# A change to a kernel

A Trainium2 kernel in raw Bass. Each change is traced through the code before it is run; then its result is given, and at the end why.

## The inputs

From the reference program:

~~~python
D_MODEL = 1024
BATCH = 1
SEQ = 256
DEPTH = 1
PLE_DIM = 256
N_DIFF_HEADS = 8
DIFF_HEAD_DIM = 64
DIFF_V_DIM = 2 * DIFF_HEAD_DIM
N_RET_HEADS = 4
RET_KEY_DIM = 128
RET_VAL_DIM = 2 * RET_KEY_DIM
D_FF = 4 * D_MODEL
Q_BLOCK = 128
RET_CHUNK = 128
EPS = 1e-6
DIFF_QK_W = N_DIFF_HEADS * 2 * DIFF_HEAD_DIM
DIFF_V_W = N_DIFF_HEADS * DIFF_V_DIM
RET_QK_W = N_RET_HEADS * RET_KEY_DIM
RET_V_W = N_RET_HEADS * RET_VAL_DIM
IN_SPLITS = (DIFF_QK_W, DIFF_QK_W, DIFF_V_W,
             RET_QK_W, RET_QK_W, RET_V_W, RET_V_W,
             D_MODEL, D_MODEL)
D_IN = sum(IN_SPLITS)
D_MIX = D_MODEL
MLA_HEADS = 8
MLA_NOPE = 64
MLA_ROPE = 32
MLA_V = 64
MLA_Q_RANK = 384
MLA_KV_RANK = 256
ROPE_BASE = 10000.0
MOBA_HEADS = 8
MOBA_HEAD_DIM = 64
MOBA_BLOCK = 256
MOBA_TOPK = 3
D_FF_2 = 2816
FFN_RES = 0.5
NEG_INF = -1e30
IN_SPLITS_2 = (MLA_Q_RANK, MLA_KV_RANK, MLA_ROPE,
             MOBA_HEADS * MOBA_HEAD_DIM, MOBA_HEADS * MOBA_HEAD_DIM, MOBA_HEADS * MOBA_HEAD_DIM)
def setup_inputs(seed=0):
    out = dict(first_inputs(seed))
    for name, value in second_inputs(seed + 1).items():
        if name != "x":
            out[name + "_2"] = value
    return out
def setup_inputs(seed=0):
    import zlib
    import numpy as np
    out = dict(_drawn_inputs(seed))
    spreads = {}
    factors = {'g_mix': 2.747,
     'lam_k1': 4.012,
     'lam_q2': 4.191,
     'g_diff_sub': 6.138,
     'g_ret_sub': 8.0,
     'g_mlp': 3.106,
     'g_ple': 200.0,
     'ffn1_norm_2': 6.52,
     'mix_norm_2': 6.453,
     'mla_q_norm_2': 8.0,
     'mla_kv_norm_2': 8.0,
     'ffn2_norm_2': 7.572,
     'final_norm_2': 20.45}
    for name, (base, spread) in spreads.items():
        noise = np.random.default_rng([zlib.crc32(name.encode()), seed]).standard_normal(out[name].shape)
        drawn = base * np.exp(spread * noise) if base else spread * noise
        out[name] = __import__('jax').numpy.asarray(drawn.astype(out[name].dtype))
    for name, factor in factors.items():
        out[name] = (out[name] * factor).astype(out[name].dtype)
    return out
~~~

## The kernel

This version passes the check below. Parts that the changes do not touch are left out, as marked.

~~~python
import math
from contextlib import ExitStack
import numpy as np
import concourse.bass as bass
from concourse import mybir
P = 128
D, TB, SEQ = 1024, 2, 256
KT = D // P
EPS = 1e-6
BIG = 1e30
RAW_SLOTS, HI_SLOTS = 6, 4
# ... lines 12 to 18 stand in the diff
LAM_INIT = 0.8 - 0.6 * math.exp(-0.3 * 0)
IN_CB = 16
FF2 = 2816
SUB = 256
MH, NOPE, ROPE, MV = 8, 64, 32, 64
QR, KVR = 384, 256
BH, BD = 8, 64
MQ = NOPE + ROPE
UNITS = [("in", 32), ("bd", 4), ("br", 4), ("out", 4), ("ff", 32), ("pl", 1), ("pg", 4),
         ("f1", 33), ("in2", 10), ("uq", 2), ("ukv", 1), ("o2", 4), ("f2", 33)]
U0, _n = {}, 0
for _name, _count in UNITS:
# ... lines 31 to 37 left out
ACC = {name: n for n, name in enumerate(["bd", "br", "out", "ff", "pg", "f1", "o2", "f2"])}
NORMS = ["mix", "mlp", "ple", "mid", "ffn1", "mix2", "ffn2", "final"]
# ... lines 40 to 84 left out
def score_maps():
# ... lines 86 to 89 left out
        if 11 <= k < 15:
            order += [("r", k - 11)]
# ... lines 92 to 105 stand in the diff
               g_mlp, w_ff1, w_ff2, g_ple, w_pg, w_pl, g_fin1, pos_d, g_ffn1, w_g1, w_u1, w_d1, g_mix2,
               w_in2, g_q, w_uq, g_kv, w_ukv, w_out2, g_ffn2, w_g2, w_u2, w_d2, g_final,
# ... lines 108 to 112 left out
    def sb(name, shape, dt=f32, where=None):
        size = (2 if dt == bf16 else 4) * int(np.prod(shape[1:]))
        if where is None:
            where = at[0]
            at[0] += -(-size // 32) * 32
        named[name] = where
        return nc.alloc_sbuf_tensor_at(name, shape, dt, offset=where)
# ... lines 120 to 124 left out
    lam_s = sb("lam_s", [P, 4])
    neglam = sb("neglam", [P, 1])
    ssy, msy, rsy = (sb(n, [P, TB * DH]) for n in ("ssy", "msy", "rsy"))
    ssr, msr, rsr = (sb(n, [P, TB * RH]) for n in ("ssr", "msr", "rsr"))
    ssc, msc, rsc = (sb(n, [P, 4]) for n in ("ssc", "msc", "rsc"))
# ... lines 130 to 136 stand in the diff
    w_hi = [sb(f"w_hi{s}", [P, UNIT], f32r) for s in range(HI_SLOTS)]
    hA = [sb(f"hA_{s}", [P, KT, SEQ], f32r) for s in ("hi", "lo")]
    hB = [sb(f"hB_{s}", [P, KT, SEQ], f32r) for s in ("hi", "lo")]
# ... lines 140 to 145 stand in the diff
    vjunk = sb("vjunk", [P, P], bf16)
    rjunk = sb("rjunk", [P, RV], bf16)
    rsm = sb("rsm", [P, 32, TB])
# ... lines 149 to 156 left out
    qaT, kaT, va, qrT, krT, vr, gr, ga, yr, sT0, sT1 = lay(
# ... lines 158 to 167 left out
    fT0, fT1, act_r, act_f, pl_s, sg, pT0, pT1, p_sb, gain_mid = lay(
# ... lines 169 to 173 left out
    (mq_tm, mk_tm, mv, mqT, mkT, cq, ckv, q_tm, k_tm, v_tm, qT, kT, pos_k, posdist, kr) = lay(
        arena, ("mq_tm", [P, TB, 512]), ("mk_tm", [P, TB, 512]), ("mv", [P, TB, 512]), ("mqT", [P, 4, SEQ]),
        ("mkT", [P, 4, SEQ]), ("cq", [P, TB, QR]), ("ckv", [P, TB, KVR + ROPE]),
        ("q_tm", [P, TB, MH, MQ]), ("k_tm", [P, TB, MH, MQ]), ("v_tm", [P, TB, MH, MV]),
        ("qT", [MQ, MH, SEQ]), ("kT", [MQ, MH, SEQ]), ("pos_k", [P, SEQ]), ("posdist", [P, 384]),
        ("kr", [P, TB, ROPE]))
# ... lines 180 to 187 left out
    bank = [ctx.enter_context(nc.psum_tensor(f"bank{i}", [P, HALF], f32)) for i in range(8)]
    acc = lambda tb, c: bank[2 * tb + c]
# ... lines 190 to 194 left out
    def sem(name):
        sems[name] = ctx.enter_context(nc.semaphore(name))
        return sems[name]
# ... lines 198 to 202 left out
    hi_ready = sem("hi_ready")
    lo_ready = sem("lo_ready")
# ... lines 205 to 219 stand in the diff
    proj_done, proj_out = sem("proj_done"), sem("proj_out")
    acc_done, acc_out = sem("acc_done"), sem("acc_out")
# ... lines 222 to 224 left out
    exp_ready = sem("exp_ready")
    comb_ready = sem("comb_ready")
# ... lines 227 to 233 stand in the diff
    csq, c_src = sem("csq"), sem("c_src")
    pos_ready, ang_ready, trig_ready = sem("pos_ready"), sem("ang_ready"), sem("trig_ready")
# ... lines 236 to 245 left out
    def _(sp):
        def load(u, pieces, turns=0):
            if u >= RAW_SLOTS:
                sp.wait_ge(unit_used, u - RAW_SLOTS + 1 + 12 * turns)
            for dst, w in pieces:
                sp.dma_start(dst, w).then_inc(raw_in[u % RAW_SLOTS], 16)
        def narrow(u, w, kt0, n, c0, cols, turns=0):
# ... lines 253 to 259 left out
        def gate_up(u, w_g, w_u, kt0, c0, turns=0):
# ... lines 261 to 281 left out
        for cb in range(IN_CB):
# ... lines 283 to 319 left out
        for n, (c0, cols) in enumerate(IN2):
# ... lines 321 to 347 left out
    def rotate(engine, link, v, out, t, cos, sin):
        half = ROPE // 2
# ... lines 350 to 354 left out
    def _(pe):
        def product(outs, h, kt, tb, u, col):
            hi, lo = (t[:, kt, tb * P:(tb + 1) * P] for t in h)
            spans = [(o, slice(col + n * HALF, col + n * HALF + o.shape[-1])) for n, o in enumerate(outs)]
# ... lines 359 to 368 stand in the diff
                    pe.wait_ge(first_lo, 4)
                elif u < 2:
                    pe.wait_ge(lo_ready, u + 1)
                todo = product(outs, h, kt0 + t, tb, u, t * cols)
                for m, (o, a, w) in enumerate(todo):
                    mm = pe.matmul(o, a, w, start=first and t == 0 and m < len(outs),
                                   stop=last and t == n - 1 and m >= len(todo) - len(outs))
            return mm
        def work_free(n, dw=0):
            if n >= 2:
                pe.wait_ge(work_out[n % 2], n // 2 + dw)
        def turn(name, blocks, dw=0):
            work_free(WB[name], dw)
            col = 0
            for blk in blocks:
                rows, cols = blk.shape[0], blk.shape[-1]
                mm = pe.transpose(work(name)[0:cols, col:col + rows], blk, ident)
                col += rows
            mm.then_inc(work_done, 1)
# ... lines 388 to 405 stand in the diff
                    middle()
            return mm
# ... lines 408 to 413 left out
        def diff_scores(h):
            for c in range(2):
                half = slice(c * DHD, (c + 1) * DHD)
                scores(("d", h, c), qaT[half], kaT[half], h)
        def apply_weights(name, a, v, cols):
# ... lines 419 to 422 left out
            pe.matmul(b[:, cols:2 * cols], a[:, 2 * P:384], v[1], start=False, stop=True).then_inc(work_done, 1)
# ... lines 424 to 440 left out
        def ret_out(h):
            pe.wait_ge(score_out, SM["r", h] + 1)
# ... lines 443 to 450 stand in the diff
        pe.wait_ge(zeros_ready, 1)
        warm_up(WARM[0])
        pe.wait_ge(ident_in, 16)
        for cb in range(IN_CB):
            u = U0["in"] + 2 * cb
            if cb >= 2:
                pe.wait_ge(proj_out, 2 * cb - 2)
# ... lines 458 to 477 stand in the diff
                        mm = products([proj(cb, tb)[:, :]], hA, 4 * j, 4, tb, u + j, HALF, j == 0, j == 1)
                        if j and tb == 0:
                            mm.then_inc(proj_done, 1)
                    mm.then_inc(unit_used, 1)
            if cb in (1, 2, 3, 4, 7, 8):
                pe.wait_ge(proj_out, 2 * cb)
# ... lines 484 to 490 stand in the diff
            if 6 <= cb < 14:
                diff_turn(cb - 6)
# ... lines 493 to 499 left out
            if cb == IN_CB - 1:
                turn_rows("ya", src, 0, (1,))
            if 11 <= cb < 15:
                ret_scores(cb - 11)
# ... lines 504 to 521 stand in the diff
                        mm.then_inc(acc_done, 1)
                    if (tb, j) in steps:
# ... lines 524 to 533 left out
        def ff_up0(u0, norm):
            narrow_block(up(0)[:, :], norm, u0, 0, HALF, lambda: src_turn(norm, 1)).then_inc(up_done, 1)
            narrow_block(up(1)[:, :], norm, u0, 1, HALF)
        def ff_turn(name, i, done, cols, di=0, blocks=range(TB)):
            for tb in blocks:
                pe.wait_ge(up_out, done - 1 + tb + 2 * di)
                turn((name, i, tb), [act_f[:, tb, j * P:(j + 1) * P] for j in range(cols // P)], di)
        def ff_up(u, name, i, steps, cols, du=0, di=0):
            for j in range(2):
                for tb in range(TB):
                    if j == 0:
                        pe.wait_ge(up_out, 2 * steps - 1 + tb + 2 * di)
                    mm = products([up(tb)[:, :]], hA, 4 * j, 4, tb, u + j, HALF, j == 0, j == 1, du)
# ... lines 547 to 555 left out
        def relu_step(i, r=0, start=False):
            v = U0["ff"] + 2 + 4 * (i - 1)
            ff_up(v, "ff", i, i, HALF, 12 * r, 3 * r)
            for j in range(2):
                for tb in range(TB):
# ... lines 561 to 564 left out
                    mm = products([acc(tb, c)[:, :] for c in range(2)], fT, 2 * j, 2, tb, v + 2 + j, D,
# ... lines 566 to 571 left out
        last = DFF // HALF - 1
        ff_turn("ff", last, 2 * (last + 1), HALF)
        def ple_product(tb):
# ... lines 575 to 577 left out
            mm = products([bank[4 + c][:, :] for c in range(2)], pT, 0, 2, tb, U0["pl"], D, True, True)
            mm.then_inc(unit_used if tb else pl_done, 1)
        ple_product(0)
        for tb in range(TB):
            turned(("ff", last, tb))
            for j in range(2):
                mm = products([acc(tb, c)[:, :] for c in range(2)], fT, 2 * j, 2, tb, u + 30 + j, D, False, j == 1)
# ... lines 585 to 651 left out
        for n, (_, cols) in enumerate(IN2):
# ... lines 653 to 678 left out
        def queries(n):
            cb = CB_UQ + n
            pe.wait_ge(proj_out, 2 * cb - 2)
            for tb in range(TB):
                turned(("cq", tb))
                mm = products([proj(cb, tb)[:, 0:QR]], cT, 0, 3, tb, U0["uq"] + n, QR, True, True)
                mm.then_inc(unit_used if tb else proj_done, 1)
        def keys_values(tb):
            pe.wait_ge(proj_out, 2 * CB_UKV)
            turned(("ckv",))
            mm = products([acc(tb, c)[:, :] for c in range(2)], [t[:, 3:5, :] for t in cT], 0, 2, tb, U0["ukv"], D,
                          True, True)
            mm.then_inc(unit_used if tb else proj_done, 1)
        def turn_heads(buf):
            for j in range(MH // 2):
                for n, (h, tb) in enumerate((h, tb) for h in (2 * j, 2 * j + 1) for tb in range(TB)):
                    mm = pe.transpose(bank[j][0:MQ, n * P:(n + 1) * P], buf[:, tb, h, :], ident)
# ... lines 696 to 705 left out
        def output(n, tb, t0=0, t1=2):
# ... lines 707 to 712 left out
        def output_step(n, tb):
            mm = output(n, tb)
# ... lines 715 to 717 left out
        for tb in range(TB):
# ... lines 719 to 730 left out
        for tb in range(TB):
# ... lines 732 to 737 left out
        for tb in range(TB):
            turn(("cat", tb, 0), [src[:, tb, k * P:(k + 1) * P] for k in range(4)])
        output(1, 1, t0=1).then_inc(unit_used, 1)
        output(2, 0)
        output(3, 0).then_inc(acc_done, 1)
        output(2, 1).then_inc(unit_used, 1)
        src_turn("ffn2", 0)
        output(3, 1).then_inc(unit_used, 1)
        gated("f2", "ffn2", DFF // HALF + FF2 // SUB)
    @block.scalar
    def _(act):
        def loads(u):
            return 32 * (u // RAW_SLOTS + (u % RAW_SLOTS > 1))
        def hi(u, turns=0):
            if u >= N_UNITS:
                return
            if u >= HI_SLOTS:
                act.wait_ge(unit_used, u - HI_SLOTS + 1 + 12 * turns)
            act.wait_ge(raw_in[u % RAW_SLOTS], loads(u) + 64 * turns)
            w = unit_width(u)
            act.activation(w_hi[u % HI_SLOTS][:, 0:w], raw[u % RAW_SLOTS][:, 0:w], ACT.Copy).then_inc(hi_ready, 1)
# ... lines 759 to 765 stand in the diff
        def squares(name, tb):
            n = SQ[name, tb]
            if name == "mix":
                for half in range(2):
                    act.wait_ge(x_in[2 * tb + half], 16)
            elif name == "ffn1":
                act.wait_ge(mid_ready, tb + 1)
            else:
                act.wait_ge(acc_out, 2 * ACC[NORM_X[name]] + tb + 1)
# ... lines 775 to 786 left out
        def proj_copy(cb):
            dst = [(qk_tm[cb % 2], 0)] * 4 + [(va, 0), (va, HALF)] + [(qk_tm[cb % 2], 0)] * 2
            dst += [(b, c) for b in (vr, gr, ga, gg) for c in (0, HALF)]
            buf, c0 = dst[cb]
# ... lines 791 to 801 left out
        def weights_copy(name, h):
            n = WB[name, h]
            act.wait_ge(work_done, n + 1)
            act.activation(aT[h % 2][:, :], work((name, h))[:, 0:384], ACT.Copy).then_inc(work_out[n % 2], 1)
        def diff_y(h):
            n = WB["v", h]
            act.wait_ge(work_done, n + 1)
            for tb in range(TB):
                y = act.activation(src[:, tb, h * P:(h + 1) * P], work(("v", h))[:, tb * P:(tb + 1) * P], ACT.Copy,
                                   scale=rsm[:, 2 * h, tb:tb + 1])
            y.then_inc(work_out[n % 2], 1)
        def ret_y(h):
            n = WB["rv", h]
            act.wait_ge(work_done, n + 1)
# ... lines 816 to 824 stand in the diff
        def first_piece(n):
            act.wait_ge(first_in[n], 16)
            u, cols = (0, slice(n * HALF, (n + 1) * HALF)) if n < 4 else (1, slice((n - 4) * 2 * HALF, (n - 3) * 2 * HALF))
            act.activation(w_hi[u][:, cols], raw[u][:, cols], ACT.Copy).then_inc(hi_ready if n in (3, 5) else first_hi, 1)
# ... lines 829 to 833 left out
        split(("mix", 1, 0))
        first_piece(4)
# ... lines 836 to 843 stand in the diff
            if 6 <= step < 14:
                weights_copy("a", step - 6)
            if k == 14:
                act.wait_ge(proj_out, 26)
                act.activation(gr[:, :, :], gr[:, :, :], ACT.Silu).then_inc(gates_ready, 1)
                act.activation(ga[:, :, 0:HALF], ga[:, :, 0:HALF], ACT.Sigmoid).then_inc(gates_ready, 1)
# ... lines 850 to 889 left out
        def step_ready(i, tb, last_unit, di=0, du=0):
# ... lines 891 to 894 left out
        def relu(i, tb, r=0):
# ... lines 896 to 916 left out
        for tb in range(TB):
# ... lines 918 to 1031 left out
        def queries_copy(n):
            for tb in range(TB):
                proj_ready(CB_UQ + n, tb, U0["uq"] + n)
                act.activation(q_tm[:, tb, 4 * n:4 * n + 4, :],
                               proj(CB_UQ + n, tb)[:, 0:QR].rearrange("p (h c) -> p h c", c=MQ), ACT.Copy,
                               scale=rsc[:, tb:tb + 1]).then_inc(proj_out, 1)
        def keys_values_copy(tb):
            proj_ready(CB_UKV, tb, U0["ukv"])
            scale = rsc[:, 2 + tb:3 + tb]
# ... lines 1041 to 1061 left out
        for tb in range(TB):
# ... lines 1063 to 1070 left out
        for tb in range(TB):
# ... lines 1072 to 1078 left out
        for tb in range(TB):
# ... lines 1080 to 1088 left out
        for tb in range(TB):
            squares("final", tb)
    @block.vector
    def _(vec):
        chain = [0]
        def link(ins):
            chain[0] += 1
            ins.then_inc(vec_step, 1)
            vec.wait_ge(vec_step, chain[0])
        def lo(u, du=0):
            if u >= N_UNITS:
                return
            vec.wait_ge(hi_ready, u + 1 + du)
            w = unit_width(u)
# ... lines 1103 to 1111 stand in the diff
        def sums_ready(name, tb):
            if tb == 0:
# ... lines 1114 to 1138 stand in the diff
            for tb, c in enumerate((slice(0, P), slice(P, 384))):
                t = vec.tensor_tensor_reduce(out=L[:, m % 4, c], in0=score(name)[:, c], in1=b[:, c], scale=-scale,
                                             scalar=3e38, op0=ALU.add, op1=ALU.min, accum_out=mn[:, m, tb:tb + 1])
# ... lines 1142 to 1157 left out
        def head_squares(name, h, buf, width, heads, sums, counter, scratch):
            n = WB[name, h]
            vec.wait_ge(work_out[n % 2], n // 2 + 1)
            for tb in range(TB):
                y = buf[:, tb, h * width:(h + 1) * width]
                k = 2 * h + tb
                if k:
                    vec.wait_ge(counter, k)
# ... lines 1166 to 1174 stand in the diff
                vec.wait_ge(hi_ready, u + 1)
            else:
# ... lines 1177 to 1188 stand in the diff
        first_piece(4)
        split(("mix", 0, 1))
        first_piece(5)
        split(("mix", 1, 1))
        lo(2)
# ... lines 1194 to 1199 stand in the diff
                                             scale=1.0, scalar=0.0, op0=ALU.mult, op1=ALU.add,
                                             accum_out=lam_s[:, n:n + 1]).then_inc(lam_prod, 1)
            if step in (1, 2, 3, 4, 7, 8):
                cb = step - 1
                dst, b0 = {0: (qaT, 0), 1: (qaT, 4), 2: (kaT, 0), 3: (kaT, 4), 6: (qrT, 0), 7: (krT, 0)}[cb]
                for tb in range(TB):
                    n = WB["qk", cb, tb]
                    vec.wait_ge(work_done, n + 1)
                    vec.tensor_copy(dst[:, b0:b0 + 4, tb * P:(tb + 1) * P],
                                    bank[6 + n % 2][:, :].rearrange("p (b t) -> p b t", t=P))\
                       .then_inc(work_out[n % 2], 1)
# ... lines 1211 to 1229 left out
            if k == 15:
                vec.wait_ge(ystd, 1)
                vec.wait_ge(gd_in, 16)
                for n in range(2 * TB):
# ... lines 1234 to 1236 left out
                    vec.scalar_tensor_tensor(out=y, in0=y, scalar=1.0 - LAM_INIT,
                                             in1=gd[:, :].unsqueeze(1).to_broadcast([P, DH // 2, P]),
                                             op0=ALU.mult, op1=ALU.mult).then_inc(src_ready, 1)
                split(("ya", 0, 0))
            lo(2 * k + 4)
        split(("ya", 0, 1))
        head_squares("rv", 3, yr, RV, RH, ssr, rsq, rjunk)
# ... lines 1244 to 1250 stand in the diff
            link(vec.tensor_tensor(y, y, r.unsqueeze(2).to_broadcast([P, RH, RV]), ALU.mult))
            vec.tensor_tensor(yr[:, tb, :], yr[:, tb, :], gr[:, tb, :], ALU.mult).then_inc(yr_src, 1)
        def gate(name, tb, g, dst):
# ... lines 1254 to 1257 left out
            t.then_inc(acc_out, 1)
        vec.wait_ge(proj_out, 2 * IN_CB)
        def mix(tb):
            gate("br", tb, gg, mix_t)
            vec.wait_ge(acc_out, 2 * ACC["br"] + tb + 1)
            for c in range(2):
                cols = slice(c * HALF, (c + 1) * HALF)
                vec.tensor_tensor(src[:, tb, cols], src[:, tb, cols], mix_t[:, tb, cols], ALU.add)\
                   .then_inc(src_ready, 1)
        vec.wait_ge(gates_ready, 2)
# ... lines 1268 to 1275 left out
        mix(0)
        lo(U0["out"])
        lo(U0["out"] + 1)
        split_rows("m", 0)
        mix(1)
# ... lines 1281 to 1291 stand in the diff
        def square(i, tb, r=0):
            vec.wait_ge(act_ready, 2 * i + tb + 1 + 6 * r)
            vec.scalar_tensor_tensor(out=act_f[:, tb, :], in0=up(tb)[:, :], scalar=0.0, in1=act_r[:, tb, :],
                                     op0=ALU.max, op1=ALU.mult).then_inc(up_out, 1)
# ... lines 1296 to 1311 left out
            for j in range(3):
                relu_step(2 + j, r)
# ... lines 1314 to 1323 stand in the diff
        def mid(tb):
            vec.wait_ge(pg_sig, tb + 1)
# ... lines 1326 to 1343 stand in the diff
        lo(U0["f1"])
        mid_norm(0)
        lo(U0["f1"] + 1)
        split_rows("ffn1", 0)
        mid(1)
# ... lines 1349 to 1352 left out
        def gated(name, norm_in, base, norm_out):
            u, n = U0[name], FF2 // SUB
            def multiply(i, tb, r=0):
                n = SQ[norm_in, tb]
                vec.wait_ge(act_ready, 2 * (base + i) + tb + 1 + 8 * r)
                vec.scalar_tensor_tensor(out=act_f[:, tb, 0:SUB], in0=up(tb)[:, SUB:2 * SUB], scalar=rs[:, n:n + 1],
                                         in1=act_r[:, tb, 0:SUB], op0=ALU.mult, op1=ALU.mult).then_inc(up_out, 1)
# ... lines 1360 to 1383 left out
            split((name, i, 1))
            lo(v + 5)
# ... lines 1386 to 1394 stand in the diff
            for tb in range(TB):
                sums_ready("f2", tb)
                for c in range(2):
                    xs = x[:, tb, c * HALF:(c + 1) * HALF]
                    a = vec.scalar_tensor_tensor(out=xs, in0=acc(tb, c)[:, :], scalar=0.5, in1=xs,
                                                 op0=ALU.mult, op1=ALU.add)
                a.then_inc(acc_out, 1)
                vec.wait_ge(gain_in, GAIN["final"])
                n = SQ["final", tb]
                vec.wait_ge(rstd_ready, n + 1)
                vec.wait_ge(acc_out, 2 * ACC["f2"] + tb + 1)
                for c in range(2):
                    cols = slice(c * HALF, (c + 1) * HALF)
                    vec.scalar_tensor_tensor(out=src[:, tb, cols], in0=x[:, tb, cols], scalar=rs[:, n:n + 1],
                                             in1=gain[:, cols], op0=ALU.mult, op1=ALU.mult).then_inc(src_ready, 1)
# ... lines 1410 to 1447 left out
        def pair_y(kind, j):
# ... lines 1449 to 1452 left out
            c0 = (2 * j + (MH if kind == "b" else 0)) * BD
# ... lines 1454 to 1468 left out
        def turned_copy(name, dst):
            n = WB[name]
            vec.wait_ge(work_done, n + 1)
            rows = dst.shape[0]
# ... lines 1473 to 1481 left out
        for tb in range(TB):
# ... lines 1483 to 1490 left out
        for tb in range(TB):
# ... lines 1492 to 1497 left out
        for tb in range(TB):
# ... lines 1499 to 1514 left out
        for tb in range(TB):
            split(("cat", tb, 1))
        lo(U0["o2"] + 1)
        for j in range(MH // 2):
            pair("l", j, j == MH // 2 - 1)
            pair_y("l", j)
            if j < 2:
                lo(U0["o2"] + 2 + j)
        for tb in range(TB):
# ... lines 1524 to 1532 stand in the diff
        gated("f2", "ffn2", DFF // HALF + FF2 // SUB, "final")
    @block.gpsimd
    def _(pool):
        chain = [0]
        def link(ins):
            chain[0] += 1
            ins.then_inc(pool_step, 1)
            pool.wait_ge(pool_step, chain[0])
        def load_gain(name, *parts):
            c0 = 0
            for g in parts:
                n = g.shape[-1]
                pool.dma_start(gain[:, c0:c0 + n], g.partition_broadcast(P)).then_inc(gain_in, 16)
                c0 += n
# ... lines 1547 to 1549 left out
        def rstd(name):
            for tb in range(TB):
                n = SQ[name, tb]
                pool.wait_ge(square_sum, n + 1)
                inverse_rms(ss[:, n:n + 1], ms[:, n:n + 1], rs[:, n:n + 1], D).then_inc(rstd_ready, 1)
        def head_bias(k, base, slope, scale):
# ... lines 1556 to 1565 stand in the diff
        pool.dma_start(gd[:, :], g_diff[0].partition_broadcast(P)).then_inc(gd_in, 16)
        pool.dma_start(decay[0][:, :], decay_d[0]).then_inc(decay_in[0], 16)
        pool.dma_start(decay[1][:, :], decay_d[1]).then_inc(decay_in[1], 16)
        rstd("mix")
        pool.wait_ge(mask_in, 16)
        for h in range(DH):
# ... lines 1572 to 1601 stand in the diff
            pool.dma_start(pos_qi[:, tb:tb + 1], pos_d[0, tb * P:(tb + 1) * P].rearrange("(p o) -> p o", o=1))\
# ... lines 1603 to 1613 stand in the diff
            inverse_rms(ss[:, m:m + 1], ms[:, m:m + 1], rs[:, m:m + 1], D).then_inc(rstd_ready, 1)
            pool.wait_ge(rstd_ready, m + 1)
# ... lines 1616 to 1626 stand in the diff
                pool.wait_ge(score_out, SM["b", h - 2] + 1)
# ... lines 1628 to 1631 left out
        for n, cols in enumerate((QR, KVR)):
# ... lines 1633 to 1637 left out
        heads = lambda t: t[:, :, :].unsqueeze(2).to_broadcast([P, TB, MH, ROPE])
        q_rot = q_tm[:, :, :, NOPE:MQ]
        pool.wait_ge(kr_ready, 1)
        rotate(pool, link, q_rot, q_rot, rot_t[:, :, :, :], heads(cos2), heads(sin2)).then_inc(rot_ready, 1)
# ... lines 1642 to 1651 stand in the diff
        "w_branch_diff", "w_branch_ret", "w_out", "g_mlp", "w_ff1", "w_ff2", "g_ple", "w_ple_gate", "w_ple", "g_final",
# ... lines 1653 to 1655 left out
def _constants():
# ... lines 1657 to 1667 left out
    half = ROPE // 2
# ... lines 1669 to 1688 left out
~~~

## The check

Each version is built for the chip and then run in the instruction-level simulator with its race detector on. The run must end, and the outputs must be finite and agree with the reference within bounds. A version can fail by a data race, a semaphore race, a deadlock, NaN or inf, wrong values, a read of memory that it has not written, or a refusal by the build. The simulator fills memory that was never written with NaN and refuses most reads of bytes that still belong to an earlier tile.

## Change 1, to the kernel above

~~~diff
--- before.py
+++ after.py
@@ -12,7 +12,7 @@
 UNIT = 2048
 HALF = 512
 LINE = 2048
-WARM = (8, 4)
+WARM = (7, 4)
 DH, DHD = 8, 64
 RH, RK, RV = 4, 128, 256
 DFF = 4096
@@ -92,14 +92,23 @@
     order += [("b", h) for h in range(BH)] + [("l", h) for h in range(MH)]
     return {name: n for n, name in enumerate(order)}
 WB, SM = work_batches(), score_maps()
-SRC = {name: 4 * n - 2 for n, name in enumerate(["mix", "ya", "m", "mlp", "ple", "ffn1", "mix2", "ffn2", "final"])}
-GAIN = {name: 16 * n for n, name in enumerate(["ret", "mlp", "ple", "ffn1", "mix2"], 1)}
-GAIN |= {"c": GAIN["mix2"] + 32, "ffn2": GAIN["mix2"] + 48, "final": GAIN["mix2"] + 64}
+SRC = {name: 4 * n for n, name in enumerate(["ya", "m", "final"])}
+GAIN = {"c": 32, "final": 48}
+X_SUM = {"mlp": "out", "ple": "ff", "ffn1": "pg", "mix2": "f1", "ffn2": "o2"}
+X_HALF = {name: TB * n for n, name in enumerate(X_SUM)}
+COLUMN = {"mix": 0, "mlp": 32, "ple": 40, "ffn1": 48, "mid": 56, "mix2": 64, "ffn2": 72, "yr": 80}
+BLOCKS = 4
 SOFT = {("d", h, c): 2 * h + c for h in range(DH) for c in range(2)}
 SOFT.update({("b", h): 2 * DH + h for h in range(BH)})
 SOFT.update({("l", h): 2 * DH + BH + h for h in range(MH)})
-SPLIT = {name: n for n, name in enumerate(
-    [x for x in WB if x[0] in ("p", "ya", "yr", "m", "ff", "f1", "f2", "cq", "ckv", "cat", *NORMS)])}
+SPLIT, LOW, _n, _m = {}, {}, 0, 0
+for _name in WB:
+    if _name[0] in COLUMN:
+        SPLIT[_name], LOW[_name] = _n, _m
+        _n, _m = _n + BLOCKS, _m + BLOCKS - 1
+    elif _name[0] in ("p", "ya", "m", "ff", "f1", "f2", "cq", "ckv", "cat"):
+        SPLIT[_name] = _n
+        _n += 1
 def alibi(h):
     return 2.0 ** (-8.0 * (h + 1) / 8)
 def two_blocks(nc, x_d, p_d, g_mix, w_in, lam_q1, lam_k1, lam_q2, lam_k2, g_diff, g_ret, w_bd, w_br, w_out,
@@ -130,7 +139,7 @@
     mn = sb("mn", [P, 32, TB])
     sm = sb("sm", [P, 32, TB])
     qc = sb("qc", [P, DH, TB])
-    gd = sb("gd", [P, P])
+    g_col = sb("g_col", [P, 96])
     at[0] = -(-at[0] // LINE) * LINE
     raw = [sb(f"raw{s}", [P, UNIT]) for s in range(RAW_SLOTS)]
     w_lo = [sb(f"w_lo{s}", [P, UNIT], f32r, named[f"raw{s}"]) for s in range(RAW_SLOTS)]
@@ -140,6 +149,8 @@
     x = sb("x", [P, TB, D])
     src = sb("src", [P, TB, D])
     gain = sb("gain", [P, D])
+    g_rows = [sb(f"g_rows{n}", [32, P], f32, named["gain"] + 4 * P * n) for n in range(3)]
+    gd = sb("gd", [P, P], f32, named["gain"] + 4 * HALF)
     junk = sb("junk", [P, D], bf16)
     masks = sb("masks", [P, P + 2 * 384])
     ident, mask, negdist = masks[:, 0:P], masks[:, P:P + 384], masks[:, P + 384:P + 768]
@@ -205,15 +216,16 @@
     unit_used = sem("unit_used")
     x_in = [sem(f"x_in{n}") for n in range(4)]
     p_in, ident_in, mask_in, lam_in, gd_in = (sem(n) for n in ("p_in", "ident_in", "mask_in", "lam_in", "gd_in"))
-    gain_in = sem("gain_in")
-    mix_in = [sem("mix_in0"), sem("mix_in1")]
-    mid_in, gains_ready = sem("mid_in"), sem("gains_ready")
+    gain_in, mid_in = sem("gain_in"), sem("mid_in")
+    g_in = [sem(f"g_in{n}") for n in range(3)]
+    g_zero, g_turned, g_ready = sem("g_zero"), sem("g_turned"), sem("g_ready")
+    half_sum, norm_lo = sem("half_sum"), sem("norm_lo")
     rs2_ready = sem("rs2_ready")
     decay_in, pos_in = [sem("decay_in0"), sem("decay_in1")], sem("pos_in")
     square_sum = sem("square_sum")
     rstd_ready = sem("rstd_ready")
     mid_ready = sem("mid_ready")
-    src_ready, mix_src = sem("src_ready"), sem("mix_src")
+    src_ready = sem("src_ready")
     work_done = sem("work_done")
     work_out = [sem("work_out0"), sem("work_out1")]
     split_hi = sem("split_hi")
@@ -227,7 +239,6 @@
     ysq, rsq = sem("ysq"), sem("rsq")
     ystd, rstd_r, cstd = sem("ystd"), sem("rstd_r"), sem("cstd")
     gates_ready = sem("gates_ready")
-    gsg_ready = sem("gsg_ready")
     yr_src = sem("yr_src")
     lam_prod, lam_exp = sem("lam_prod"), sem("lam_exp")
     pl_done, pl_out, pg_sig = sem("pl_done"), sem("pl_out"), sem("pg_sig")
@@ -359,10 +370,12 @@
             part = {"hi": w_hi[u % HI_SLOTS], "lo": w_lo[u % RAW_SLOTS]}
             return [(o, x_part, part[p][:, c]) for x_part, p in ((hi, "hi"), (hi, "lo"), (lo, "hi"))
                     for o, c in spans]
-        def products(outs, h, kt0, n, tb, u, cols, first, last, du=0, t0=0):
+        def products(outs, h, kt0, n, tb, u, cols, first, last, du=0, t0=0, operand=None):
             if u > 1:
                 pe.wait_ge(lo_ready, u + 1 + du)
             for t in range(t0, n):
+                if operand:
+                    block_ready((operand, tb, (kt0 + t) // BLOCKS), (kt0 + t) % BLOCKS)
                 if u == 0 and tb == 0 and t < 3:
                     pe.wait_ge(first_lo, t + 1)
                 elif u == 1 and tb == 0 and t < 2:
@@ -388,18 +401,25 @@
         def turned(name, dw=0):
             n = WB[name]
             pe.wait_ge(work_out[n % 2], n // 2 + 1 + dw)
+        def block_ready(name, n):
+            if n < BLOCKS - 1:
+                pe.wait_ge(norm_lo, LOW[name] + n + 1)
+            else:
+                turned(name)
         def turn_rows(name, buf, tb, halves=range(2)):
             for h in halves:
                 if name in SRC:
                     pe.wait_ge(src_ready, SRC[name] + 2 * tb + h + 1)
+                elif name in X_SUM and h == 0:
+                    pe.wait_ge(half_sum, X_HALF[name] + tb + 1)
+                elif name in X_SUM:
+                    pe.wait_ge(acc_out, 2 * ACC[X_SUM[name]] + tb + 1)
                 turn((name, tb, h), [buf[:, tb, (4 * h + j) * P:(4 * h + j + 1) * P] for j in range(4)])
         def src_turn(name, tb):
-            turn_rows(name, src, tb)
+            turn_rows(name, x if name in X_SUM else src, tb)
         def narrow_block(out, name, u, tb, cols, middle=None):
             for j in range(2):
-                if name:
-                    turned((name, tb, j))
-                mm = products([out], hA, 4 * j, 4, tb, u + j, cols, j == 0, j == 1)
+                mm = products([out], hA, 4 * j, 4, tb, u + j, cols, j == 0, j == 1, operand=name)
                 if tb:
                     mm.then_inc(unit_used, 1)
                 if middle and j == 0:
@@ -443,8 +463,10 @@
             pe.wait_ge(proj_out, 20)
             apply_weights(("rv", h), sT[h % 2], [vr[:, tb, h * RV:(h + 1) * RV] for tb in range(TB)], RV)
         def mix_turn(tb, half):
-            pe.wait_ge(mix_src if half else src_ready, tb + 1)
-            turn(("mix", tb, half), [src[:, tb, (4 * half + j) * P:(4 * half + j + 1) * P] for j in range(4)])
+            pe.wait_ge(x_in[2 * tb + half], 16)
+            turn(("mix", tb, half), [x[:, tb, (4 * half + j) * P:(4 * half + j + 1) * P] for j in range(4)])
+        def gain_turn(n):
+            pe.transpose(bank[4][:, 32 * n:32 * n + 32], g_rows[n][0:32, :], ident[0:32, 0:32]).then_inc(g_turned, 1)
         def warm_up(n):
             for _ in range(n):
                 pe.matmul(bank[5][:, :], junk[:, 0:P], junk[:, 0:HALF], start=True, stop=True)
@@ -458,20 +480,18 @@
             if cb == 0:
                 sums = [[proj(0, tb)[:, :]] for tb in range(TB)]
                 mix_turn(0, 0)
+                pe.wait_ge(g_in[0], 16)
+                gain_turn(0)
                 warm_up(WARM[1])
-                turned(("mix", 0, 0))
-                products(sums[0], hA, 0, 2, 0, 0, HALF, True, False)
+                products(sums[0], hA, 0, 2, 0, 0, HALF, True, False, operand="mix")
                 mix_turn(1, 0)
-                products(sums[0], hA, 0, 4, 0, 0, HALF, False, False, t0=2)
+                products(sums[0], hA, 0, 4, 0, 0, HALF, False, False, t0=2, operand="mix")
                 mix_turn(0, 1)
-                turned(("mix", 1, 0))
-                products(sums[1], hA, 0, 4, 1, 0, HALF, True, False).then_inc(unit_used, 1)
-                turned(("mix", 0, 1))
-                products(sums[0], hA, 4, 2, 0, 1, HALF, False, False)
+                products(sums[1], hA, 0, 4, 1, 0, HALF, True, False, operand="mix").then_inc(unit_used, 1)
+                products(sums[0], hA, 4, 2, 0, 1, HALF, False, False, operand="mix")
                 mix_turn(1, 1)
-                products(sums[0], hA, 4, 4, 0, 1, HALF, False, True, t0=2).then_inc(proj_done, 1)
-                turned(("mix", 1, 1))
-                products(sums[1], hA, 4, 4, 1, 1, HALF, False, True).then_inc(unit_used, 1)
+                products(sums[0], hA, 4, 4, 0, 1, HALF, False, True, t0=2, operand="mix").then_inc(proj_done, 1)
+                products(sums[1], hA, 4, 4, 1, 1, HALF, False, True, operand="mix").then_inc(unit_used, 1)
             else:
                 for j in range(2):
                     for tb in range(TB):
@@ -484,7 +504,13 @@
                 for tb in range(TB):
                     turn(("qk", cb - 1, tb),
                          [qk_tm[(cb - 1) % 2][:, tb, j * P:(j + 1) * P] for j in range(4)])
+            if cb == 2:
+                pe.wait_ge(g_in[1], 64)
+                gain_turn(1)
+                pe.wait_ge(g_in[2], 48)
+                gain_turn(2)
             if cb == 5:
+                pe.wait_ge(g_ready, 2)
                 turned(("qk", 3, 0))
                 turned(("qk", 3, 1))
                 diff_scores(0)
@@ -504,18 +530,19 @@
         def acc_free(name, tb):
             if n := 2 * ACC[name]:
                 pe.wait_ge(acc_out, n - 1 + tb)
-        def unit(h, u0, j, tb):
-            return products([acc(tb, c)[:, :] for c in range(2)], h, 2 * j, 2, tb, u0 + j, D, j == 0, j == 3)
+        def unit(h, u0, j, tb, operand):
+            return products([acc(tb, c)[:, :] for c in range(2)], h, 2 * j, 2, tb, u0 + j, D, j == 0, j == 3,
+                            operand=operand if operand in COLUMN else None)
         def square_product(name, h, u0, operand, before=None, steps=()):
             steps = dict(steps)
             for tb in range(TB):
                 acc_free(name, tb)
                 for j in range(4):
-                    if j % 2 == 0:
+                    if j % 2 == 0 and operand not in COLUMN:
                         turned((operand, tb, j // 2))
                     if j == 0 and before:
                         before(tb)
-                    mm = unit(h, u0, j, tb)
+                    mm = unit(h, u0, j, tb, operand)
                     if tb:
                         mm.then_inc(unit_used, 1)
                     elif j == 3:
@@ -759,7 +786,13 @@
         def split(name, di=0):
             act.wait_ge(work_done, WB[name] + 1 + 2 * di)
             (dst, _), b = rows_of(name)
-            act.activation(dst, b, ACT.Copy).then_inc(split_hi, 1)
+            if name[0] not in COLUMN:
+                act.activation(dst, b, ACT.Copy).then_inc(split_hi, 1)
+                return
+            c0 = COLUMN[name[0]] + BLOCKS * name[2]
+            act.wait_ge(g_ready, 1 if name[0] == "mix" else 2)
+            for n in range(BLOCKS):
+                act.activation(dst[:, n, :], b[:, n, :], ACT.Copy, scale=g_col[:, c0 + n:c0 + n + 1]).then_inc(split_hi, 1)
         def split_rows(name, tb):
             for h in range(2):
                 split((name, tb, h))
@@ -816,9 +849,8 @@
             act.activation(yr[:, :, h * RV:(h + 1) * RV], work(("rv", h))[:, :].rearrange("p (t n) -> p t n", n=RV),
                            ACT.Copy).then_inc(work_out[n % 2], 1)
         act.dma_start(ident, masks_d[:, 0:P]).then_inc(ident_in, 16)
-        for c in range(2):
-            cols = slice(c * HALF, (c + 1) * HALF)
-            act.dma_start(gain[:, cols], g_mix[0, cols].partition_broadcast(P)).then_inc(mix_in[c], 16)
+        act.wait_ge(g_zero, 1)
+        act.dma_start(g_rows[0][0:8, :], g_mix[0].rearrange("(k p) -> k p", p=P)).then_inc(g_in[0], 16)
         act.wait_ge(nhalf_ready, 1)
         act.activation(vjunk[:, 0:1], nhalf[:, 0:1], ACT.Square).then_inc(act_warm, 1)
         act.wait_ge(act_warm, 1)
@@ -836,8 +868,8 @@
         split(("mix", 0, 1))
         first_piece(5)
         split(("mix", 1, 1))
+        hi(2)
         squares("mix", 0)
-        hi(2)
         squares("mix", 1)
         for k in range(IN_CB + 1):
             step = k - 1
@@ -1103,9 +1135,17 @@
             vec.tensor_tensor(w_lo[u % RAW_SLOTS][:, 0:w], raw[u % RAW_SLOTS][:, 0:w],
                               w_hi[u % HI_SLOTS][:, 0:w].bitcast(f32), ALU.subtract).then_inc(lo_ready, 1)
         def split(name, di=0):
-            vec.wait_ge(split_hi, SPLIT[name] + 1 + 2 * di)
             (hi, dst), b = rows_of(name)
-            vec.tensor_tensor(dst, b, hi.bitcast(f32), ALU.subtract).then_inc(work_out[WB[name] % 2], 1)
+            if name[0] not in COLUMN:
+                vec.wait_ge(split_hi, SPLIT[name] + 1 + 2 * di)
+                vec.tensor_tensor(dst, b, hi.bitcast(f32), ALU.subtract).then_inc(work_out[WB[name] % 2], 1)
+                return
+            c0 = COLUMN[name[0]] + BLOCKS * name[2]
+            for n in range(BLOCKS):
+                vec.wait_ge(split_hi, SPLIT[name] + n + 1)
+                vec.scalar_tensor_tensor(out=dst[:, n, :], in0=b[:, n, :], scalar=g_col[:, c0 + n:c0 + n + 1],
+                                         in1=hi[:, n, :].bitcast(f32), op0=ALU.mult, op1=ALU.subtract)\
+                   .then_inc(norm_lo if n < BLOCKS - 1 else work_out[WB[name] % 2], 1)
         def split_rows(name, tb):
             for h in range(2):
                 split((name, tb, h))
@@ -1114,25 +1154,12 @@
                 vec.wait_ge(acc_done, ACC[name] + 1)
             else:
                 vec.wait_ge(unit_used, U0[name] + dict(UNITS)[name])
-        def by_gain(name, tb, c):
-            cols = slice(c * HALF, (c + 1) * HALF)
-            if name == "mix":
-                vec.wait_ge(mix_in[c], 16)
-            else:
-                vec.wait_ge(gain_in, GAIN[name])
-            vec.tensor_tensor(src[:, tb, cols], x[:, tb, cols], gain[:, cols], ALU.mult).then_inc(src_ready, 1)
-        def x_add(name, tb, scale, norm):
+        def x_add(name, tb, scale):
             sums_ready(name, tb)
             for c in range(2):
                 xs = x[:, tb, c * HALF:(c + 1) * HALF]
-                a = vec.scalar_tensor_tensor(out=xs, in0=acc(tb, c)[:, :], scalar=scale, in1=xs,
-                                             op0=ALU.mult, op1=ALU.add)
-                if c == 0:
-                    link(a)
-                else:
-                    a.then_inc(acc_out, 1)
-                    vec.wait_ge(acc_out, 2 * ACC[name] + tb + 1)
-                by_gain(norm, tb, c)
+                vec.scalar_tensor_tensor(out=xs, in0=acc(tb, c)[:, :], scalar=scale, in1=xs,
+                                         op0=ALU.mult, op1=ALU.add).then_inc(acc_out if c else half_sum, 1)
         def logits(name, b, scale):
             m = SOFT[name]
             vec.wait_ge(score_done, SM[name] + 1)
@@ -1166,9 +1193,6 @@
                 vec.tensor_tensor_reduce(out=scratch[:, 0:width], in0=y, in1=y, scale=1.0, scalar=0.0, op0=ALU.mult,
                                          op1=ALU.add, accum_out=sums[:, tb * heads + h:tb * heads + h + 1])\
                    .then_inc(counter, 1)
-        def first_operand(tb, half):
-            vec.wait_ge(x_in[2 * tb + half], 16)
-            by_gain("mix", tb, half)
         def first_piece(n):
             u, cols = (0, slice(n * HALF, (n + 1) * HALF)) if n < 4 else (1, slice((n - 4) * 2 * HALF, (n - 3) * 2 * HALF))
             if n in (3, 5):
@@ -1177,12 +1201,15 @@
                 vec.wait_ge(first_hi, min(n, 3) + 1)
             vec.tensor_tensor(w_lo[u][:, cols], raw[u][:, cols], w_hi[u][:, cols].bitcast(f32), ALU.subtract)\
                .then_inc(lo_ready if n in (3, 5) else first_lo, 1)
+        vec.memset(g_rows[0][:, :], 0.0).then_inc(g_zero, 1)
+        vec.memset(g_rows[2][:, :], 0.0).then_inc(g_zero, 1)
         vec.memset(junk[:, 0:HALF], 0.0).then_inc(zeros_ready, 1)
-        first_operand(0, 0)
+        vec.wait_ge(g_turned, 1)
+        vec.tensor_copy(g_col[:, 0:32], bank[4][:, 0:32]).then_inc(g_ready, 1)
         first_piece(0)
+        vec.wait_ge(g_ready, 1)
         split(("mix", 0, 0))
         first_piece(1)
-        first_operand(1, 0)
         first_piece(2)
         first_piece(3)
         split(("mix", 1, 0))
@@ -1194,6 +1221,10 @@
         for k in range(IN_CB):
             step = k - 1
             if k == 3:
+                vec.wait_ge(g_turned, 3)
+                link(vec.tensor_copy(g_col[:, 32:96], bank[4][:, 32:96]))
+                g1, g2 = (g_col[:, COLUMN[name]:COLUMN[name] + KT] for name in ("ffn1", "mid"))
+                vec.tensor_tensor(g1, g1, g2, ALU.mult).then_inc(g_ready, 1)
                 vec.wait_ge(lam_in, 64)
                 for n in range(2):
                     vec.tensor_tensor_reduce(out=lam_w[:, n, :], in0=lam_v[:, 2 * n, :], in1=lam_v[:, 2 * n + 1, :],
@@ -1244,7 +1275,8 @@
         lo(U0["bd"] + 3)
         split_rows("ya", 1)
         vec.wait_ge(rstd_r, 1)
-        vec.wait_ge(gsg_ready, 1)
+        vec.wait_ge(gates_ready, 1)
+        vec.wait_ge(g_ready, 2)
         for tb in range(TB):
             y = yr[:, tb, :].rearrange("p (h c) -> p h c", c=RV)
             r = rsr[:, tb * RH:(tb + 1) * RH]
@@ -1281,11 +1313,11 @@
         lo(U0["out"] + 2)
         lo(U0["out"] + 3)
         split_rows("m", 1)
-        x_add("out", 0, 1.0, "mlp")
+        x_add("out", 0, 1.0)
         lo(U0["ff"])
         lo(U0["ff"] + 1)
         split_rows("mlp", 0)
-        x_add("out", 1, 1.0, "mlp")
+        x_add("out", 1, 1.0)
         split_rows("mlp", 1)
         lo(U0["ff"] + 2)
         lo(U0["ff"] + 3)
@@ -1314,10 +1346,10 @@
         for tb in range(TB):
             split(("ff", 7, tb))
         lo(U0["pg"])
-        x_add("ff", 0, 1.0, "ple")
+        x_add("ff", 0, 1.0)
         lo(U0["pg"] + 1)
         split_rows("ple", 0)
-        x_add("ff", 1, 1.0, "ple")
+        x_add("ff", 1, 1.0)
         lo(U0["pg"] + 2)
         lo(U0["pg"] + 3)
         split_rows("ple", 1)
@@ -1326,18 +1358,13 @@
             for c in range(2):
                 cols = slice(c * HALF, (c + 1) * HALF)
                 link(vec.tensor_tensor(sg[:, tb, cols], sg[:, tb, cols], pl_s[:, tb, cols], ALU.mult))
-                a = vec.tensor_tensor(x[:, tb, cols], x[:, tb, cols], sg[:, tb, cols], ALU.add)
-                if c == 0:
-                    link(a)
-                    vec.wait_ge(gains_ready, 1)
-                else:
-                    a.then_inc(acc_out, 1)
-                    vec.wait_ge(acc_out, 2 * ACC["pg"] + tb + 1)
-                by_gain("ffn1", tb, c)
+                vec.tensor_tensor(x[:, tb, cols], x[:, tb, cols], sg[:, tb, cols], ALU.add)\
+                   .then_inc(acc_out if c else half_sum, 1)
         def mid_norm(tb):
             n = SQ["mid", tb]
+            vec.wait_ge(mid_in, 16)
             vec.wait_ge(rstd_ready, n + 1)
-            vec.wait_ge(src_ready, SRC["ffn1"] + 2 * tb + 2)
+            vec.wait_ge(work_done, WB["ffn1", tb, 1] + 1)
             vec.scalar_tensor_tensor(out=x[:, tb, :], in0=x[:, tb, :], scalar=rs[:, n:n + 1], in1=gain_mid[:, :],
                                      op0=ALU.mult, op1=ALU.mult).then_inc(mid_ready, 1)
         mid(0)
@@ -1386,9 +1413,9 @@
             if norm_out == "final":
                 final_norm()
             else:
-                x_add(name, 0, 0.5, norm_out)
+                x_add(name, 0, 0.5)
                 split_rows(norm_out, 0)
-                x_add(name, 1, 0.5, norm_out)
+                x_add(name, 1, 0.5)
                 split_rows(norm_out, 1)
                 lo(v + 6)
         def final_norm():
@@ -1524,9 +1551,9 @@
             split(("cat", tb, 0))
         lo(U0["f2"])
         lo(U0["f2"] + 1)
-        x_add("o2", 0, 1.0, "ffn2")
+        x_add("o2", 0, 1.0)
         split_rows("ffn2", 0)
-        x_add("o2", 1, 1.0, "ffn2")
+        x_add("o2", 1, 1.0)
         split_rows("ffn2", 1)
         lo(U0["f2"] + 2)
         lo(U0["f2"] + 3)
@@ -1556,10 +1583,13 @@
             pool.tensor_scalar(bias[k % 2][:, :], base, slope / scale, 1.0, ALU.mult, ALU.mult).then_inc(bias_ready, 1)
         pool.memset(nhalf[:, :], -0.5).then_inc(nhalf_ready, 1)
         pool.wait_ge(nhalf_ready, 1)
-        for tb in range(TB):
-            pool.wait_ge(x_in[2 * tb + 1], 16)
-            pool.wait_ge(mix_in[1], 16)
-            pool.tensor_tensor(src[:, tb, HALF:D], x[:, tb, HALF:D], gain[:, HALF:D], ALU.mult).then_inc(mix_src, 1)
+        def gain_rows(n, *rows):
+            for k, g in enumerate(rows):
+                pool.dma_start(g_rows[n][8 * k:8 * k + 8, :], g.rearrange("(k p) -> k p", p=P)).then_inc(g_in[n], 16)
+        pool.wait_ge(unit_used, 1)
+        gain_rows(1, g_mlp[0], g_ple[0], g_ffn1[0], g_fin1)
+        pool.wait_ge(g_zero, 2)
+        gain_rows(2, g_mix2[0], g_ffn2[0], g_ret[0])
         pool.dma_start(masks[:, P:], masks_d[:, P:]).then_inc(mask_in, 16)
         for n, lam in enumerate((lam_q1, lam_k1, lam_q2, lam_k2)):
             pool.dma_start(lam_v[:, n, :], lam[0].partition_broadcast(P)).then_inc(lam_in, 16)
@@ -1572,30 +1602,20 @@
             if h >= 2:
                 pool.wait_ge(score_out, SM["d", h - 2, 1] + 1)
             head_bias(h, negdist, alibi(h), DHD ** -0.5)
-        pool.wait_ge(src_ready, TB)
-        pool.wait_ge(mix_src, TB)
-        load_gain("ret", g_ret[0])
         for h in (2, 3):
             pool.wait_ge(score_out, SM["r", h - 2] + 1)
             pool.dma_start(decay[h % 2][:, :], decay_d[h]).then_inc(decay_in[h % 2], 16)
         pool.wait_ge(ysq, TB * DH)
         inverse_rms(ssy[:, :], msy[:, :], rsy[:, :], P).then_inc(ystd, 1)
-        pool.wait_ge(gates_ready, 1)
-        pool.wait_ge(gain_in, GAIN["ret"])
-        pool.tensor_tensor(gr[:, :, :], gr[:, :, :], gain[:, :].unsqueeze(1).to_broadcast([P, TB, D]), ALU.mult)\
-            .then_inc(gsg_ready, 1)
         pool.wait_ge(rsq, TB * RH)
         inverse_rms(ssr[:, :], msr[:, :], rsr[:, 0:TB * RH], RV).then_inc(rstd_r, 1)
-        pool.wait_ge(gsg_ready, 1)
-        load_gain("mlp", g_mlp[0])
         pool.wait_ge(square_sum, SQ["mlp", 0] + 1)
         pool.dma_start(p_sb[:, :, :], p_d.rearrange("(b p) n -> p b n", p=P)).then_inc(p_in, 16)
         rstd("mlp")
         n = SQ["mlp", 0]
         pool.wait_ge(rstd_ready, n + 2)
         pool.tensor_tensor(rs2[:, :], rs[:, n:n + 2], rs[:, n:n + 2], ALU.mult).then_inc(rs2_ready, 1)
-        pool.wait_ge(src_ready, SRC["mlp"] + 2 * TB)
-        load_gain("ple", g_ple[0])
+        pool.wait_ge(acc_out, 2 * ACC["out"] + TB)
         pool.dma_start(gain_mid[:, :], g_fin1.partition_broadcast(P)).then_inc(mid_in, 16)
         pool.dma_start(pos_ki[:, :], pos_d[0].partition_broadcast(P)).then_inc(pos_in, 16)
         for tb in range(TB):
@@ -1603,11 +1623,6 @@
                 .then_inc(pos_in, 16)
         pool.dma_start(freq[:, :], freq_d.partition_broadcast(P)).then_inc(pos_in, 16)
         rstd("ple")
-        pool.wait_ge(src_ready, SRC["ple"] + 2 * TB)
-        load_gain("ffn1", g_ffn1[0])
-        pool.wait_ge(gain_in, GAIN["ffn1"])
-        pool.wait_ge(mid_in, 16)
-        pool.tensor_tensor(gain[:, :], gain[:, :], gain_mid[:, :], ALU.mult).then_inc(gains_ready, 1)
         for tb in range(TB):
             m, n = SQ["mid", tb], SQ["ffn1", tb]
             pool.wait_ge(square_sum, m + 1)
@@ -1616,11 +1631,8 @@
             pool.wait_ge(square_sum, n + 1)
             link(inverse_rms(ss[:, n:n + 1], ms[:, n:n + 1], rs[:, n:n + 1], D))
             pool.tensor_tensor(rs[:, n:n + 1], rs[:, n:n + 1], rs[:, m:m + 1], ALU.mult).then_inc(rstd_ready, 1)
-        pool.wait_ge(src_ready, SRC["ffn1"] + 2 * TB)
-        load_gain("mix2", g_mix2[0])
+        load_gain("c", g_q[0], g_kv[0])
         rstd("mix2")
-        pool.wait_ge(src_ready, SRC["mix2"] + 2 * TB)
-        load_gain("c", g_q[0], g_kv[0])
         pool.wait_ge(pos_ready, 1)
         def block_bias(h):
             if h >= 2:
@@ -1642,10 +1654,8 @@
         for h in range(4, BH):
             block_bias(h)
         pool.wait_ge(c_src, 4)
-        load_gain("ffn2", g_ffn2[0])
+        load_gain("final", g_final)
         rstd("ffn2")
-        pool.wait_ge(src_ready, SRC["ffn2"] + 2 * TB)
-        load_gain("final", g_final)
         rstd("final")
     ctx.close()
 _INS = ["x", "p", "g_mix", "w_in", "lam_q1", "lam_k1", "lam_q2", "lam_k2", "g_diff_sub", "g_ret_sub",
~~~

### Trace

1. The hunks in order, no judgement.
- WARM is (7, 4). SRC keeps ya/m/final, and GAIN keeps c=32, final=48. X_SUM, X_HALF, COLUMN, BLOCKS=4 and LOW are new. SPLIT counts 4 per norm or yr batch.
- `gd` moves into `gain` at byte 2048. `g_rows[n]` sit in `gain` at 512n. `g_col` is [P, 96].
- Semaphores g_in, g_zero, g_turned, g_ready, half_sum and norm_lo are added. mix_in, mix_src, gains_ready and gsg_ready go.
- PE: waits per block, norm transposes read `x`, `gain_turn` writes bank[4].
- ACT and Vector: splits run as four blocks scaled by `g_col`. `by_gain` goes.
- `x_add` and `mid` lose the link on their first add to `x`. `mid_norm` waits on mid_in and work_done.
- Pool: row loads replace the gain loads for ret, mlp, ple, ffn1, mix2 and ffn2, and the three gain multiplies go.

2. Space and aliasing. `g_rows` cover bytes 0..1535 of `gain`, `gd` covers 2048..2559, and `gain` has 4096, so they are disjoint. `g_col` takes 384 bytes where `gd` took 512. `load_gain("c")` writes elements 0..639, over `g_rows` and part of `gd`. `gd` is last read at k == 15. Pool reaches the load only after `square_sum` for ffn1, far down that chain. `load_gain("final")` follows `pool.wait_ge(c_src, 4)`.

3. Are all 32 rows of each transpose written? Rows of g_rows[0]: memset, then 8 by DMA after `act.wait_ge(g_zero, 1)`. g_rows[1]: four gains of 8 rows, 64 on g_in[1]. g_rows[2]: memset, then 24 rows after `pool.wait_ge(g_zero, 2)`, 48 on g_in[2]. PE waits for 16, 64 and 48, the full DMA counts. No unwritten byte is read.

4. Index check. Row 8k+j of `g_rows[n]` holds features j*128..j*128+127 of gain k. Its transpose lands in bank[4] column 32n+8k+j. mlp is 32, ple 40, ffn1 48, mid 56; mix2 64, ffn2 72, yr 80. A half h, block n uses COLUMN+4h+n, which is feature block 4h+n, the block that `turn_rows` placed there. Operand shapes are [32,128] with identity [32,32] into [128,32], legal for the array.

5. bank[4] ordering. The first copy waits `g_turned` 1. PE writes columns 32..95 only at cb == 2, after products that needed norm_lo, which Vector raised after g_ready 1. Vector reads them after `vec.wait_ge(g_turned, 3)`. Scores start at cb == 5 behind `pe.wait_ge(g_ready, 2)`. The product of the ffn1 and mid columns follows a link and carries the second g_ready increment. Warm-up uses bank[5].

6. Can k == 3 on Vector hang? PE reaches `gain_turn(1)` after cb 2, units 4 and 5, and the turn of qk 1. Its work slots need the qk 0 copies, made at k == 2. Vector has run lo(4), lo(6) and lo(8) at the loop ends; the odd ones are in left-out lines. For its row loads Pool needs unit_used 1 and g_zero 2, behind the wait for its own `nhalf_ready`. No printed wait closes a cycle.

7. Start of the kernel. Vector: memsets, g_turned 1, g_col copy, piece 0, split (0,0). PE: x_in[0], turn, g_in[0], gain_turn(0), then products. t=0 needs norm_lo 1, t=1 needs 2, t=2 needs 3, t=3 uses `turned`. For (mix,1,0), LOW is 3 if it comes second in work order, so the waits are 4, 5 and 6. The turn of (0,1) is the third batch and waits for the split of (0,0). Vector never needs it before that point.

8. Counts. Every normed split adds 4 to split_hi, 3 to norm_lo and 1 to work_out, matching SPLIT, LOW and the old parity count. The loop term `2 * di` stays on unnormed names. src_ready now has ya 1..4, m 5..8, final 9..12, matching 0, 4 and 8. half_sum gets two each from out, ff, mid, f1 and o2, matching 0, 2, 4, 6 and 8.

9. Is `x` overwritten under a transpose? `mid_norm` waits `work_done` for (ffn1, tb, 1). The `x_add` calls wait for sums that PE issues after those transposes, and PE completes in order. Does that new wait hang? For tb 0, `mid(0)` has raised half_sum 5 and acc_out 9, and the ple splits have freed both work banks. For tb 1, PE turns in the middle of `narrow_block`, after unit f1 alone; lo(f1) and the splits of (ffn1,0,*) precede mid(1). The exact place of mid_norm(1) is left out.

10. Removed links. `mid_norm` reads the `x` that `mid` wrote; rstd_ready comes through Pool from ACT squares that waited acc_out, so the read is ordered. Half 0 carries its own increment, and a reader on acc_out relies on the later instruction of the same Vector queue. `final_norm` takes both halves after one increment in the same way.

11. The retention gain moves from `gr` to the yr blocks. It is one factor per feature, so it commutes with the head scale and gate. Vector waits gates_ready 1 before it reads `gr`. Pool no longer writes it.

12. Work bank during a split. ACT reads block n+1 while Vector reads block n, in one bank and all quadrants. `vec.wait_ge(split_hi, SPLIT[name] + n + 1)` orders only block n. The Trainium skill's PSUM page says that two engines reading one bank and quadrant together raise PSUM_COLLISION on the chip. No line closes this. Bytes are only read there, and writes to hi and lo are ordered. PE rewrites the bank only after the last block's work_out. Whether the race detector counts two reads as a conflict is not shown by any line.

13. Operand rules. ACT reads PSUM with a [P,1] SBUF scale. Vector takes one PSUM tensor, one SBUF tensor and a pointer scalar. Pool touches no PSUM. All are legal.

14. Weighing. Counts, columns, aliasing and waits agree. The riskiest access is the overlapping ACT and Vector read of a work bank: a real hazard on silicon, but read against read, with no value at stake in an ordering check. The riskiest write is `mid_norm` over `x`, now closed by `vec.wait_ge(work_done, WB["ffn1", tb, 1] + 1)`. The version is expected to pass; a bank conflict is the main alternative.

Verdict before the run: it passes the check (chance of passing: 66 in 100).

### Result

The version failed with a data race.

~~~text
PsumBankConflict: PSUM bank conflict (core 0): DVE READ(bank6) and the earlier Activation READ(bank6) both use PSUM bank 6, partitions 0-31, and nothing orders them: the earlier instruction is Activation instruction #8 and engine DVE is only synchronized with Activation instructions through #5.
Prior Instruction I-5660 : ACT Activation out=[dt.float32r@hA_hi_85_set+768:[[2048, 128], [1, 128]]] in=[dt.float32@bank6_set+384:[[512, 128], [1, 128]], 0, dt.float32@g_col_68_set+3:[[96, 128], [1, 1]], 0] func=ActivationFunctionType.Copy  update:S[split_hi]++1
Current Instruction I-7029 : DVE TensorScalarPtr wait:S[split_hi]>=1 out=[dt.float32r@hA_lo_86_set:[[2048, 128], [1, 128]]] in=[dt.float32@bank6_set:[[512, 128], [1, 128]], dt.float32@g_col_68_set:[[96, 128], [1, 1]], dt.float32@hA_hi_85_set:[[2048, 128], [1, 128]]] op0=AluOpType.mult reverse0=False op1=AluOpType.subtract reverse1=False apply_transpose=False is_tensor_scalar_addr=False is_scalar_tensor_tensor=True is_tensor_tensor_scan=False negate_second_output=False  update:S[norm_lo]++1
~~~

## Trying a fix

Step 12 found this: Activation #8 reads bank 6 at +384, block 3, while DVE's block 0 waits `split_hi` for 1, synchronized only through Activation #5. DVE must wait for all four copies; one wait before its loop covers every normed batch.

~~~diff
--- before.py
+++ after.py
@@ -1142,6 +1142,6 @@
                 return
             c0 = COLUMN[name[0]] + BLOCKS * name[2]
+            vec.wait_ge(split_hi, SPLIT[name] + BLOCKS)
             for n in range(BLOCKS):
-                vec.wait_ge(split_hi, SPLIT[name] + n + 1)
                 vec.scalar_tensor_tensor(out=dst[:, n, :], in0=b[:, n, :], scalar=g_col[:, c0 + n:c0 + n + 1],
                                          in1=hi[:, n, :].bitcast(f32), op0=ALU.mult, op1=ALU.subtract)\
~~~

The wait counts exactly the four ACT reads of the batch, so no Vector read can meet one of them in its bank; the next batch uses the other bank. ACT's four copies need nothing from Vector in between, so no cycle is added, and every increment stays as counted. The remaining risk is a second fault that this one hid, in the start order, the aliases in `gain` or bank 4. The traced counts there agree, so a pass is likelier. Chance of passing: 80 in 100.

The patched version passed the check.

The run confirms that waiting for all four copies removes the bank conflict; the patched version was not run on a chip. The patch cures the fault. It gives up the overlap, inside one batch, of ACT copying a later block while Vector works on an earlier one. The gains by column and the PE's start per block through `norm_lo` stay. Every normed batch passes through this one `split`, so no second place needs mending.

## Why change 1 failed

The deciding rule is that two engines' accesses are kept apart by bank and quadrant, whatever the columns, and that a read against a read counts. It stands in the message and in the Trainium skill's PSUM page. Before the change a single ACT copy read the whole bank, and `SPLIT[name] + 1 + 2 * di` made Vector wait for it. The page reports `PSUM_COLLISION` and mostly wrong data for colliding ScalarE and VectorE reads.

The trace in hindsight. Step 12 found the place and the rule, and wrote "No line closes this". Step 14 then discounted it as "read against read, with no value at stake in an ordering check". That was assumed. The PSUM page that step 12 cites says that colliding readers mostly get wrong data, so values are at stake.

The check lists data races without exempting reads, and the result counts this pair of reads as one. The patched version changed only this wait and passed, so the counts that steps 7 and 8 traced hold.

Step 10 closed weakly, by comparing with `final_norm` instead of naming a rule; the patched version keeps that code and passes. Step 2 misstates one overlap: `load_gain("c")` writes elements 0 to 639, which are bytes 0 to 2559, so it covers all of `gd` (2048 to 2559) and not part of it. The patched version keeps the layout, so this did not cause the failure.

To carry over. When one PSUM read is cut into blocks with an increment each, check that the other engine waits for the last block of that bank and not only its own, since two reads of one bank and quadrant by different engines already conflict.
